# A change to a kernel

A Trainium2 kernel in raw Bass for eight cores. Each change is traced through the code before it is run; then its result is given, and at the end why.

## The inputs

From the reference program:

~~~python
D_MODEL = 1024
BATCH = 8
SEQ = 2048
DEPTH = 1
DEC_BATCH = 128
DEC_SEQ = 8
PAST_LEN = 16384
POOL_WINDOWS = (2, 4, 8, 16)
N_POOL_GROUPS = len(POOL_WINDOWS)
POOL_GROUP = D_MODEL // 8
D_POOL = N_POOL_GROUPS * POOL_GROUP
POOL_BUF = max(POOL_WINDOWS) - 1
HEAD_DIM = 128
D_HGRN = D_MODEL
N_HEADS = D_HGRN // HEAD_DIM
CHUNK = 64
D_FF = ((8 * D_MODEL // 3 + 255) // 256) * 256
D_IN = D_POOL + 4 * D_HGRN + 2 * D_MODEL
ALPHA = (2.0 * DEPTH) ** 0.25
BETA = (8.0 * DEPTH) ** -0.25
LN_EPS = 1e-5
RMS_EPS = 1e-6
def setup_inputs(seed: int = 0) -> dict:
    key = jax.random.key(seed)
    ks = jax.random.split(key, 24)
    nrm = lambda k, shape, s: jax.random.normal(k, shape, jnp.float32) * s
    Dl = DEPTH
    return {
        "x_prompt": nrm(ks[0], (BATCH, SEQ, D_MODEL), 1.0),
        "x_sample": nrm(ks[1], (DEC_BATCH, DEC_SEQ, D_MODEL), 1.0),
        "state_pool": nrm(ks[2], (Dl, DEC_BATCH, POOL_BUF, D_POOL), 1.0),
        "state_hgrn": nrm(ks[3], (Dl, DEC_BATCH, N_HEADS, HEAD_DIM, HEAD_DIM), 0.5),
        "c_prompt": nrm(ks[4], (BATCH, D_MODEL), 1.0),
        "c_sample": nrm(ks[5], (DEC_BATCH, D_MODEL), 1.0),
        "w_ada": nrm(ks[6], (Dl, D_MODEL, 6 * D_MODEL), 0.5 * D_MODEL ** -0.5),
        "b_ada": nrm(ks[7], (Dl, 6 * D_MODEL), 0.01),
        "w_in": nrm(ks[8], (Dl, D_MODEL, D_IN), D_MODEL ** -0.5),
        "w_pool_grp": nrm(ks[9], (Dl, N_POOL_GROUPS, POOL_GROUP, POOL_GROUP), POOL_GROUP ** -0.5),
        "pool_scale": 1.0 + nrm(ks[10], (Dl, D_POOL), 0.1),
        "lb_logits": nrm(ks[11], (Dl + 1, D_HGRN), 0.1),
        "hgrn_norm_w": 1.0 + nrm(ks[12], (Dl, D_HGRN), 0.1),
        "w_a": nrm(ks[13], (Dl, D_POOL, D_MODEL), BETA * D_POOL ** -0.5),
        "w_b": nrm(ks[14], (Dl, D_HGRN, D_MODEL), BETA * D_HGRN ** -0.5),
        "w_out": nrm(ks[15], (Dl, D_MODEL, D_MODEL), BETA * D_MODEL ** -0.5),
        "ln1_g": 1.0 + nrm(ks[16], (Dl, D_MODEL), 0.1),
        "ln1_b": nrm(ks[17], (Dl, D_MODEL), 0.01),
        "w_gate": nrm(ks[18], (Dl, D_MODEL, D_FF), D_MODEL ** -0.5),
        "w_up": nrm(ks[19], (Dl, D_MODEL, D_FF), D_MODEL ** -0.5),
        "w_down": nrm(ks[20], (Dl, D_FF, D_MODEL), BETA * D_FF ** -0.5),
        "ln2_g": 1.0 + nrm(ks[21], (Dl, D_MODEL), 0.1),
        "ln2_b": nrm(ks[22], (Dl, D_MODEL), 0.01),
    }
~~~

## The kernel

This version passes the check below. Parts that the changes do not touch are left out, as marked.

~~~python
import numpy as np
from contextlib import ExitStack
import concourse.bass as bass
import concourse.mybir as mybir
from concourse.bass_utils import run_bass_kernel_spmd
F32 = mybir.dt.float32
BF16 = mybir.dt.bfloat16
I32 = mybir.dt.int32
AF = mybir.ActivationFunctionType
ALU = mybir.AluOpType
ALPHA = 2.0 ** 0.25
LN_EPS = 1e-5
# ... lines 13 to 15 left out
NT = 2176
NWB = 6
NSTG = 3
NCONS = 1104
TILES = [(0, 512), (512, 512), (1024, 512), (1536, 512), (2048, 128)]
def build_nc():
    nc = bass.Bass("TRN2", target_bir_lowering=False)
    din = lambda n, s: nc.dram_tensor(n, list(s), F32, kind="ExternalInput").ap()
    dout = lambda n, s: nc.dram_tensor(n, list(s), F32, kind="ExternalOutput").ap()
# ... lines 25 to 37 left out
    d_spT = din("spT", [128, 4, 16, 15])
    d_shg = din("shg", [16, 8, 128, 128])
    o_yT = dout("yT", [128, 8, NT])
    o_zpp = dout("zpp", [128, 4, 15])
# ... lines 42 to 46 left out
    with es:
        ARENA_F = 53200
        arena = es.enter_context(nc.sbuf_tensor("arena", [128, ARENA_F], F32))
        apos = [0]
        def carve_at(off, nel, dt):
            nb = nel * (2 if dt == BF16 else 4)
            assert off % 4 == 0 and off + nb <= ARENA_F * 4, "arena overflow"
            a = arena[:, off // 4:(off + nb + 3) // 4]
            return a.bitcast(BF16)[:, :nel] if dt == BF16 else a
        def carve(nel, dt):
            off = apos[0]
            apos[0] += (nel * (2 if dt == BF16 else 4) + 63) // 64 * 64
            return carve_at(off, nel, dt)
        v3 = lambda a, n0: a.rearrange("p (a b) -> p a b", a=n0)
        s3 = lambda a: a.rearrange("p (a b) -> p a b", a=16)
        CONS = carve(NCONS, F32)
        SMALL = carve(64, F32)
# ... lines 64 to 71 left out
        WPG = v3(carve(512, BF16), 4)
        Z32 = carve(128, F32)
# ... lines 74 to 76 left out
        WBF = [carve(2048, BF16) for _ in range(NWB)]
# ... lines 78 to 81 left out
        UT = v3(carve(8 * NT, BF16), 8)
        HT = UT
        yhg_off = apos[0]
        YHG = v3(carve(8 * NT, BF16), 8)
# ... lines 86 to 106 left out
        SBF = [v3(carve(8 * 128, BF16), 8) for _ in range(3)]
        NHP = [carve(128, F32) for _ in range(2)]
        RS = [carve(17, F32) for _ in range(2)]
# ... lines 110 to 112 left out
        RSB = [v3(carve(36, BF16), 2) for _ in range(2)]
        h_end = apos[0]
        XIN = [v3(carve_at(yhg_off + i * 16384, 4096, F32), 8) for i in range(2)]
        WPGS = carve_at(yhg_off, 512, F32)
        apos[0] = g_off
# ... lines 118 to 136 stand in the diff
        TS1 = carve_at(x2_off + 12288 + 8192, 1024, F32)
        late_off = yhg_off + 64 * 1024
        AT, S_off = [], late_off + 12 * 1024
        for u in range(22):
            row = []
            for ti in range(4):
                if u >= 6:
                    off = yhg_off + (16 * ti + u - 6) * 1024
                elif u >= 4:
                    off = late_off + (4 + 2 * ti + u - 4) * 1024
                elif ti == 3:
# ... lines 148 to 157 left out
        WD = [carve_at(x2_off + 12288 + i * 2816, 1408, BF16) for i in range(4)]
# ... lines 159 to 168 left out
        INVC = v3(CONS[:, 400:464], 4)
        E64, E8 = CONS[:, 464:976], CONS[:, 976:1104]
        PSC = SMALL[:, 0:4]
# ... lines 172 to 174 left out
        PS = [es.enter_context(nc.psum_tensor("PS%d" % i, [128, 512], F32)) for i in range(8)]
# ... lines 176 to 179 left out
        units, UI = [], {}
# ... lines 181 to 212 left out
        wslot = lambda w: WBF[w % NWB] if w < wd0 else WD[w - wd0]
        HJ = [(h, t) for h in range(8) for t in range(5)]
        NJ = len(HJ)
# ... lines 216 to 232 left out
        def ring(kind, i, sem, v):
            RI[(kind, i)] = len(RO)
            RO.append((kind, i))
            RC.append((sem, v))
# ... lines 237 to 241 left out
        for it in range(NJ + LAGY + 1):
# ... lines 243 to 249 left out
            if 0 <= it - LAGY < NJ:
                ring("rb", it - LAGY, "y", it - LAGY + 1)
            if it < NJ and it % 5 == 4:
# ... lines 253 to 255 left out
        freed = {}
        for i in range(24):
            freed[UI[("ada", i)]] = ("mod", i + 1)
        for h in range(8):
            freed[UI[("q", h)]] = ("pg", 5 * h + 5)
# ... lines 261 to 269 stand in the diff
        FO += [(u, ti) for u in (2, 3) for ti in range(3)] + [(u, 3) for u in range(4)] + [(u, 4) for u in range(4)]
        FSTEP = {}
        for f, o in enumerate((19, 22, 27, 30, 40, 40, 41, 42, 43, 44, 45, 46, 47, 48, 49, 50)):
            FSTEP.setdefault(o, []).append(f)
# ... lines 274 to 277 left out
        FPREV, before = [], {}
        for f in range(110):
            FPREV.append(before.get(FSET[f]))
            before[FSET[f]] = f
            freed[UI[("gu", FO[f][0])]] = ("ff", 2 * f + 2)
        names = ["cst", "sml", "ctl", "bad", "wpl", "setup", "sct", "wpgc", "co", "mod", "modt", "modx", "cast", "xi0", "xi1", "u", "us",
                 "pf", "pq", "pg", "pv", "ktt", "att", "kv", "po", "rs", "rb",
# ... lines 285 to 291 stand in the diff
        s = {n: es.enter_context(nc.semaphore(n)) for n in names}
        LAGS = {0: (3, 6, 4, 7), 1: (1, 3, 2, 4)}
        def ln_steps(which, kind):
            lp, lb, ls, lq = LAGS[which]
            at = {}
            for ti in range(5):
                if kind == "pair":
                    for k in range(8):
                        at.setdefault(8 * ti + k + lp, []).append(("pair", ti, k))
                    at.setdefault(8 * ti + 7 + lb, []).append(("bcast", ti, 0))
                if kind == "dve":
# ... lines 303 to 313 left out
        def _(e):
            def unit_ready(w):
                e.wait_ge(s["cast"], w + 1)
# ... lines 317 to 322 left out
            def mm8(out, wv, col, act, c0, n, sem, kc=8):
                for k in range(kc):
                    i = e.matmul(out, lhsT=wv[:, k, col:col + 128], rhs=act[:, k, c0:c0 + n], start=k == 0, stop=k == kc - 1)
                i.then_inc(sem, 1)
            def mods(i):
# ... lines 328 to 330 left out
                bk = rbank("mod", i)
# ... lines 332 to 335 left out
            def scores(i):
# ... lines 337 to 339 left out
                if i:
                    e.wait_ge(s["kc"], i)
# ... lines 342 to 354 left out
            def states(i):
                h, t = HJ[i]
                e.wait_ge(s["kc"], i + 1)
                e.wait_ge(s["vt"], i + 1)
                if i:
                    e.wait_ge(s["st"], ST0[i])
                    if h:
                        e.wait_ge(s["sa"], 4 * h)
# ... lines 363 to 366 left out
                else:
                    e.wait_ge(s["vx"], h + 1)
                    for g in range(4):
                        if g >= 2:
                            e.wait_ge(s["sa"], 4 * h + g - 1)
                        e.matmul(PS[5 + g % 2][:, :], lhsT=KTT[g * 32:(g + 1) * 32, 0, :], rhs=VX[g * 32:(g + 1) * 32, :, :],
                                 start=True, stop=True).then_inc(s["kv"], 1)
            def outs(i):
# ... lines 375 to 377 left out
                if i:
                    e.wait_ge(s["t1"], i)
                    e.wait_ge(s["os"], i)
# ... lines 381 to 397 left out
            def sums(i):
                nt = TILES[HJ[i][1]][1] // 128
                e.wait_ge(s["os"], i + 1)
# ... lines 401 to 405 left out
            def spread(i):
                h, t = HJ[i]
                nt = TILES[t][1] // 128
                bk = rbank("rb", i)
                e.wait_ge(s["nv"], 15 * (h + 1))
                for ti in range(nt):
# ... lines 412 to 417 stand in the diff
                mods(i)
            def decay_in(i):
                h, t = HJ[i]
                c0, n = TILES[t]
                bk = rbank("f", i)
                unit_ready(UI[("q", h)])
                if h == 0:
                    e.wait_ge(s["u"], t + 1)
                mm8(bk[:, :n], v3(wslot(UI[("q", h)]), 8), 128, UT, c0, n, s["pf"])
            decay_in(0)
            for it in range(NJ + LAGY + 1):
# ... lines 429 to 440 left out
                if i < NJ:
                    bk = rbank("g", i)
# ... lines 443 to 446 left out
                if i < NJ:
                    bk = rbank("v", i)
                    for ti in range(n // 128):
                        for k in range(8):
                            m = e.matmul(bk[:, ti * 128:(ti + 1) * 128], lhsT=UT[:, k, c0 + ti * 128:c0 + (ti + 1) * 128], rhs=vo[:, k, 0:128], start=k == 0, stop=k == 7)
                    m.then_inc(s["pv"], 1)
                if 0 <= it - 2 < NJ:
                    sums(it - 2)
                if 0 <= it - LAGY < NJ:
                    spread(it - LAGY)
# ... lines 457 to 496 stand in the diff
                if kind == "pair":
                    m = 8 * c + k
                    ring_ = RBD if which else RBQ
                    if k == 0 and c:
                        e.wait_ge(s["lnv"], c)
                    for z_ in range(2):
                        e.wait_ge(s["rbq"], 2 * m + 1 + z_)
                        for tt in range(nt):
                            i = e.matmul(PS[4][:, 4 * z_ + tt:4 * z_ + tt + 1], lhsT=ring_[2 * (m % 4) + z_][:, tt * 128:(tt + 1) * 128], rhs=ONESB[:, 0:1], start=k == 0 and z_ == 0 and tt == 0, stop=k == 7 and z_ == 1 and tt == nt - 1)
# ... lines 506 to 527 left out
            e.wait_ge(s["mrg"], 40)
# ... lines 529 to 562 left out
        def _(e):
            done = [0]
            def cast_to(w1):
                while done[0] <= min(w1, NU - 1):
                    w = done[0]
                    done[0] += 1
                    nel = units[w][1]
                    e.wait_ge(s["stg%d" % stg_slot[w]], 16 * stg_cnt[w])
                    if NWB <= w < wd0:
                        sem, v = freed[w - NWB]
                        e.wait_ge(s[sem], v)
                    if w >= wd0 + 4:
                        e.wait_ge(s["ff"], 220)
                    e.activation(out=wslot(w)[:, :nel], in_=STG[stg_slot[w]][:, :nel], func=AF.Copy).then_inc(s["cast"], 1)
            def copy_kt(i):
# ... lines 578 to 582 left out
                e.activation(out=KTT[:, :nt, :], in_=pkb[:, :nt, :], func=AF.Copy).then_inc(s["kc"], 1)
            def squares(i):
# ... lines 585 to 588 left out
                e.activation(out=OSQ[:, :n], in_=PS[7][:, :n], func=AF.Square).then_inc(s["os"], 1)
            def state_copies(i):
                h, t = HJ[i]
                if t < 4:
                    for z_ in range(2):
                        e.wait_ge(s["st"], ST0[i] + 4 * z_ + 4)
                        if i >= 2:
                            e.wait_ge(s["po"], i - 1)
                        e.activation(out=SBF[NP[i] % 3][:, 4 * z_:4 * z_ + 4, :], in_=SH[:, 4 * z_:4 * z_ + 4, :], func=AF.Copy).then_inc(s["sb"], 1)
                    if t == 3:
                        if h >= 2:
                            e.wait_ge(s["nps"], 16 * (h - 1))
                        e.activation(out=NHP[h % 2], in_=SH[:, 7, :], func=AF.Identity, scale=C1[:, h:h + 1]).then_inc(s["np"], 1)
            e.wait_ge(s["wpl"], 16)
            e.activation(out=WPG, in_=v3(WPGS, 4), func=AF.Copy).then_inc(s["wpgc"], 1)
# ... lines 604 to 606 left out
            e.activation(out=TMP8, in_=TMP8, func=AF.Tanh, scale=0.5).then_inc(s["sct"], 1)
# ... lines 608 to 610 left out
            def decay_f(i):
# ... lines 612 to 616 left out
                e.activation(out=FA[i % 2][:, :n], in_=PS[RI[("f", i)] % NRING][:, :n], func=AF.Tanh, scale=0.5).then_inc(s["th"], 1)
# ... lines 618 to 620 left out
                e.activation(out=FF[i % 2][:, :n], in_=FA[i % 2][:, :n], func=AF.Identity, scale=C1[:, h:h + 1], bias=C0[:, h:h + 1]).then_inc(s["fa"], 1)
            decay_f(0)
            for it in range(NJ + 2):
# ... lines 624 to 646 left out
                if i < NJ:
# ... lines 648 to 652 left out
                    e.activation(out=VT[i % 3][:, :n // 128, :], in_=v3(PS[RI[("v", i)] % NRING][:, :n], n // 128), func=AF.Copy, scale=-1.0).then_inc(s["vt"], 1)
                    if t == 3:
                        e.wait_ge(s["s0l"], 16 * (h + 1))
                        if h:
                            e.wait_ge(s["po"], 5 * h)
# ... lines 658 to 694 stand in the diff
                X = XD[ti] if which else XR[ti % 3]
                if kind == "pair":
                    m = 8 * c + k
                    ring_ = RBD if which else RBQ
# ... lines 699 to 701 left out
                    e.activation(out=ring_[2 * (m % 4)][:, :n], in_=X[:, k, :n], func=AF.Copy).then_inc(s["rbq"], 1)
# ... lines 703 to 705 left out
                for kk in (2 * k, 2 * k + 1):
                    if which:
                        e.activation(out=X[:, kk, :n], in_=X[:, kk, :n], func=AF.Identity, scale=LG2[:, kk:kk + 1], bias=LB2[:, kk:kk + 1]).then_inc(s["yl"], 1)
                    elif ti < 4:
                        e.activation(out=HT[:, kk, TILES[ti][0]:TILES[ti][0] + n], in_=X[:, kk, :n], func=AF.Identity, scale=GS[:, kk:kk + 1], bias=BS[:, kk:kk + 1]).then_inc(s["ht"], 1)
            def gate(f):
                n = TILES[FO[f][1]][1]
                e.wait_ge(s["ff"], 2 * f + 1)
                if f >= 2:
# ... lines 715 to 721 stand in the diff
                for part in steps.get(o, []):
                    ln_part(0, part)
                if o in (2, 4):
                    cast_to(UI[("gu", o // 2 - 1)])
                if o == 39:
                    cast_to(UI[("gu", 3)])
                if o in (41, 43):
                    cast_to(UI[("gu", o // 2 - 16)])
# ... lines 730 to 744 left out
        def _(e):
            TT = lambda out, in0, in1, op: e.tensor_tensor(out=out, in0=in0, in1=in1, op=op)
            STT = lambda out, in0, sc, in1, op0, op1: e.scalar_tensor_tensor(out=out, in0=in0, scalar=sc, in1=in1, op0=op0, op1=op1)
# ... lines 748 to 752 left out
            def seq(i):
                i.then_inc(s["dv"], 1)
                nseq[0] += 1
            def seq_wait():
                e.wait_ge(s["dv"], nseq[0])
            def mods(i):
                e.wait_ge(s["mod"], i + 1)
                TT(MODT[:, 2 * i:2 * i + 2, :], v3(PS[RI[("mod", i)] % NRING][:, 0:34], 2), BADAT[:, 2 * i:2 * i + 2].unsqueeze(2).to_broadcast([128, 2, 17]), ALU.add).then_inc(s["modt"], 1)
            def phase1(t):
# ... lines 762 to 768 left out
                else:
                    xs = X[:, :, 0:128]
                    seq(TT(x8(xs), x8(xs), mrow8(8), ALU.mult))
                    seq_wait()
                    TT(x8(UT[:, :, c0:c0 + n]), x8(xs), mrow8(0), ALU.add).then_inc(s["u"], 1)
            def mask(i):
# ... lines 775 to 781 left out
                TT(AM[i % 2][:, :nt, :], v3(PS[3][:, :n], nt), MK.unsqueeze(1).to_broadcast([128, nt, 128]), ALU.mult).then_inc(s["am"], 1)
            def decay(i):
# ... lines 784 to 789 left out
                if i >= 2:
                    e.wait_ge(s["st"], ST0[i - 1])
# ... lines 792 to 804 left out
                STT(QD[i % 3][:, :n], QS[i % 2][:, :n], C1[:, h:h + 1], P[:, :n], ALU.mult, ALU.mult).then_inc(s["qd"], 1)
# ... lines 806 to 808 left out
                STT(KT[i % 2][:, :n], FA[i % 2][:, :n], -1.0, RR[:, :n], ALU.add, ALU.mult).then_inc(s["kt"], 1)
                if t == 4:
                    if h:
                        e.wait_ge(s["po"], i - 4)
                    TT(QX, QS[i % 2][:, :n], P[:, :n], ALU.mult).then_inc(s["qx"], 1)
            def states(i):
                h, t = HJ[i]
                if t < 4:
                    e.wait_ge(s["kv"], KV0[i] + 8)
                    for c in range(8):
                        if ST0[i] + c:
                            e.wait_ge(s["st"], ST0[i] + c)
# ... lines 821 to 825 left out
                        STT(SH[:, c, :], src, PP[i % 2][:, c * 64 + 63:c * 64 + 64], PS[5 + c % 2][:, (c // 2) * 128:(c // 2 + 1) * 128], ALU.mult, ALU.add).then_inc(s["st"], 1)
                        next(root[0], None)
                else:
                    for g in range(4):
                        e.wait_ge(s["kv"], KV0[i] + g + 1)
                        e.wait_ge(s["s0p"], h + 1)
                        STT(S0[:, g * 4:(g + 1) * 4, :], v3(PS[5 + g % 2][:, :], 4), C1[:, h:h + 1], S0[:, g * 4:(g + 1) * 4, :], ALU.mult, ALU.add).then_inc(s["sa"], 1)
            def gated(i):
                h, t = HJ[i]
                c0, n = TILES[t]
                e.wait_ge(s["os"], i + 1)
                e.wait_ge(s["sg"], i + 1)
                STT(T1[h % 2][:, c0:c0 + n], PS[7][:, :n], NW2[:, h:h + 1], SG[i % 3][:, :n], ALU.mult, ALU.mult).then_inc(s["t1"], 1)
            def row_sums(i):
# ... lines 840 to 842 left out
                TS(RS[h % 2][:, 4 * t:4 * t + nt], PS[4][:, 256:256 + nt], 128.0 * RMS_EPS, None, ALU.add).then_inc(s["rsc"], 1)
            def rsqrt_head(h):
# ... lines 845 to 850 left out
                TS(RY.bitcast(I32), RY.bitcast(I32), -1, 0x5f3759df, ALU.mult, ALU.add).then_inc(nw, 1)
# ... lines 852 to 855 left out
                for _ in range(3):
                    e.wait_ge(nw, v)
                    TT(RT, RY, RY, ALU.mult).then_inc(nw, 1)
                    yield
                    e.wait_ge(nw, v + 1)
                    TT(RT, RT, RH, ALU.mult).then_inc(nw, 1)
                    yield
                    e.wait_ge(nw, v + 2)
                    STT(RY, RT, 1.5, RY, ALU.add, ALU.mult).then_inc(nw, 1)
# ... lines 865 to 872 left out
                TT(RT, RY, B[:, 0, 0:17], ALU.subtract).then_inc(nw, 1)
# ... lines 874 to 877 left out
            def normed(i):
# ... lines 879 to 882 left out
                TT(YHG[:, h, c0:c0 + n], T1[h % 2][:, c0:c0 + n], PS[RI[("rb", i)] % NRING][:, :n], ALU.mult).then_inc(s["y"], 1)
# ... lines 884 to 888 left out
            e.memset(Z32, 0.0).then_inc(s["setup"], 1)
# ... lines 890 to 893 left out
            TT(TMP8, SMALL[:, 4:12], SMALL[:, 12:20], ALU.subtract).then_inc(s["co"], 1)
            e.wait_ge(s["sct"], 2)
            TS(C0, TMP8, 0.25, 0.75, ALU.mult, ALU.add).then_inc(s["co"], 1)
            TS(C1, TMP8, -0.25, 0.25, ALU.mult, ALU.add).then_inc(s["co"], 1)
# ... lines 898 to 902 left out
            TS(MODT[:, 8:16, :], MODT[:, 8:16, :], 1.0, None, ALU.add).then_inc(s["modx"], 1)
# ... lines 904 to 931 left out
            TS(MODT[:, 32:40, :], MODT[:, 32:40, :], 1.0, None, ALU.add).then_inc(s["modx"], 1)
# ... lines 933 to 936 left out
            TT(gcol(GS), gcol(LG1), MODT[:, 32:40, 0:1], ALU.mult).then_inc(s["modx"], 1)
            seq(TT(gcol(BS), gcol(LB1), MODT[:, 32:40, 0:1], ALU.mult))
            seq_wait()
            TT(gcol(BS), gcol(BS), MODT[:, 24:32, 0:1], ALU.add).then_inc(s["modx"], 1)
            e.wait_ge(s["y"], NJ)
            e.wait_ge(s["sb"], SB0[NJ])
# ... lines 943 to 995 stand in the diff
                nt = n // 128
                X = XD[ti] if which else XR[ti % 3]
                mean, rstd = LNC[:, 0:nt], LNC[:, 4:4 + nt]
                msq, var, hx, lo = [LNC[:, 8 + 8 * a_:8 + 8 * a_ + nt] for a_ in range(4)]
                if kind == "small":
                    e.wait_ge(s["lns"], 8 * c + 8)
                    seq(TS(mean, PS[4][:, 0:nt], 1.0 / 1024, None, ALU.mult))
                    seq_wait()
                    seq(TT(msq, mean, mean, ALU.mult))
                    seq_wait()
                    STT(var, PS[4][:, 4:4 + nt], 1.0 / 1024, msq, ALU.mult, ALU.subtract).then_inc(s["lnv"], 1)
                    e.wait_ge(s["lnv"], c + 1)
                    seq(TS(var, var, EPS2, None, ALU.add))
                    seq_wait()
                    seq(TS(rstd.bitcast(I32), var.bitcast(I32), 1, None, ALU.arith_shift_right))
                    seq_wait()
                    seq(TS(rstd.bitcast(I32), rstd.bitcast(I32), -1, 0x5f3759df, ALU.mult, ALU.add))
                    seq(TS(hx, var, -0.5, None, ALU.mult))
                    for _ in range(3):
                        seq_wait()
                        seq(TT(msq, rstd, rstd, ALU.mult))
                        seq_wait()
                        seq(TT(msq, msq, hx, ALU.mult))
                        seq_wait()
                        seq(STT(rstd, msq, 1.5, rstd, ALU.add, ALU.mult))
                    seq_wait()
# ... lines 1022 to 1025 left out
                    seq_wait()
                    seq(TT(L, V, SPL[:, 0, :], ALU.subtract))
                    seq_wait()
                    seq(e.tensor_copy(out=SPL[:, 1, :], in_=L))
                    seq_wait()
                    seq(TT(L, L, SPL[:, 1, :], ALU.subtract))
                    seq_wait()
# ... lines 1033 to 1037 left out
                TT(xs, xs, PS[6][:, :n].unsqueeze(1).to_broadcast([128, 2, n]), ALU.subtract).then_inc(s["lnm"], 1)
                e.wait_ge(s["lnm"], 4 * c + q + 1)
                TT(xs, xs, PS[7][:, :n].unsqueeze(1).to_broadcast([128, 2, n]), ALU.mult).then_inc(s["lnx"], 1)
                if which == 0 and ti == 4 and q == 3:
# ... lines 1042 to 1045 left out
                    seq_wait()
                    TT(x8(HT[:, :, 2048:2176]), x8(T8), mrow8(24), ALU.add).then_inc(s["ht"], 8)
            def evict(which, o):
# ... lines 1049 to 1058 left out
                if ti < 4:
                    STT(X[:, j, :n], PS[o % (4 if which else 2)][:, :n], mcol(pk + j), X[:, j, :n], ALU.mult, ALU.add).then_inc(sem, 1)
                else:
# ... lines 1062 to 1065 left out
                    seq_wait()
                    TT(X[:, j, :n], t_, X[:, j, :n], ALU.add).then_inc(sem, 1)
            LNTS = Z32
            e.wait_ge(s["modx"], 6)
            e.wait_ge(s["mrg"], 40)
            def gate_mul(f):
# ... lines 1072 to 1075 left out
                TT(AT[u][ti], TF[f % 2][:, :n], PS[2 * FSET[f] + 1][:, :n], ALU.mult).then_inc(s["at"], 1)
# ... lines 1077 to 1095 left out
        def _(e):
            for i in range(NJ):
# ... lines 1098 to 1115 left out
                else:
                    if t < 2:
                        w = UI[("ada", 8 + 2 * h + t)]
                    else:
                        w = UI[("qv"[t - 2], h + 1)] if h < 7 else UI[("pool", t - 2)]
                    sem, v = freed[w - NWB]
                    e.wait_ge(s["stg%d" % stg_slot[w]], 16 * stg_cnt[w])
# ... lines 1123 to 1132 stand in the diff
                for k in range(8):
                    e.wait_ge(s["lnx"], 4 * ti + k // 2 + 1)
                    if ti < 4:
                        e.wait_ge(s["ht"], 8 * ti + k + 1)
                    e.tensor_scalar(out=X[:, k, :n], in0=X[:, k, :n], scalar1=LG1[:, k:k + 1], scalar2=LB1[:, k:k + 1], op0=ALU.mult, op1=ALU.add).then_inc(s["xa"], 1)
        @block.sync
        def _(e):
            issued = [0]
            def load_to(w1):
                while issued[0] <= min(w1, NU - 1):
                    w = issued[0]
                    issued[0] += 1
                    src, nel = units[w]
                    if last_in[w] is not None:
                        e.wait_ge(s["cast"], last_in[w] + 1)
                    e.dma_start(out=STG[stg_slot[w]][:, :nel], in_=src).then_inc(s["stg%d" % stg_slot[w]], 16)
# ... lines 1149 to 1153 left out
            def head_out(h):
                e.wait_ge(s["np"], h + 1)
                e.dma_start(out=o_nhp[h], in_=NHP[h % 2]).then_inc(s["nps"], 16)
                e.wait_ge(s["sa"], 4 * h + 4)
                e.dma_start(out=o_nhs[:, h].rearrange("n k v -> k n v"), in_=S0).then_inc(s["s0s"], 16)
# ... lines 1159 to 1171 left out
            for h in range(8):
                if h:
                    head_out(h - 1)
                    e.wait_ge(s["s0s"], 16 * h)
                else:
                    load_xin(4)
                e.dma_start(out=S0, in_=d_shg[:, h].rearrange("n k v -> k n v")).then_inc(s["s0l"], 16)
                load_to(UI[("q", h + 2)] if h < 6 else (UI[("pool", 0)] if h == 6 else UI[("ma", 0)]))
# ... lines 1180 to 1191 stand in the diff
                e.dma_start(out=XR[ti % 3][:, :, 0:n], in_=d_xT[:, :, c0:c0 + n]).then_inc(s["xr%d" % (ti % 3)], 16)
            def spill(ti):
                c0, n = TILES[ti]
# ... lines 1195 to 1198 left out
            e.wait_ge(s["mg"], 160)
# ... lines 1200 to 1228 left out
            e.wait_ge(s["s0s"], 16 * 8)
            e.wait_ge(s["zpo"], 64)
            e.wait_ge(s["zso"], 64)
# ... lines 1232 to 1238 left out
def prep_inputs(x_prompt, x_sample, state_pool, state_hgrn, c_prompt, c_sample,
# ... lines 1240 to 1245 left out
    w_pool_grp, pool_scale, lb_logits, hgrn_norm_w = f(w_pool_grp)[0], f(pool_scale)[0], f(lb_logits), f(hgrn_norm_w)[0]
# ... lines 1247 to 1283 left out
    for g in range(4):
        wdw = 2 << g
# ... lines 1286 to 1328 left out
~~~

## The check

Each version is built for the chip and then run in the instruction-level simulator with its race detector on. The run must end, and the outputs must be finite and agree with the reference within bounds. A version can fail by a data race, a semaphore race, a deadlock, NaN or inf, wrong values, a read of memory that it has not written, or a refusal by the build. The simulator fills memory that was never written with NaN and refuses most reads of bytes that still belong to an earlier tile. The race detector takes semaphore waits and drains, with what follows from them, as order. Queue order serves between TensorE's matmuls and transposes, except in the row-tile case below; on another engine it does not order a compute instruction's write after an earlier compute instruction's read, whatever the distance. It also counts as data races, when nothing orders them, two engines on one PSUM bank and 32-partition quadrant, reads included; two matmuls from different row tiles of one tiling mode into one bank and quadrant; and two Pool instructions in which different Q7 cores both read or both write the same 16 partitions, the cores being counted from each operand's start partition. A wait on an engine's compute instruction covers its earlier compute instructions. Most reads of SBUF or PSUM bytes last written under another tensor's name are refused, padding included.

## Change 1, to the kernel above

~~~diff
--- before.py
+++ after.py
@@ -118,19 +118,18 @@
         YPOOL = v3(carve(4 * NT, BF16), 4)
         mrg_off = apos[0]
         MRG = v3(carve(8 * NT, BF16), 8)
-        PA, PB = [carve_at(mrg_off + i * 8448, 2064, F32) for i in range(2)]
+        TB = [carve_at(mrg_off + (4 + 2 * j) * 2 * NT, NT, F32) for j in range(2)]
         m_off = apos[0]
-        ZP = [carve(2064, F32) for _ in range(2)]
-        MT = [carve(NT, BF16) for _ in range(2)]
+        TA = [carve(512, F32) for _ in range(4)]
+        tm_off = apos[0]
+        ZP = [carve(528, F32) for _ in range(3)]
+        PA, PB = [carve(528, F32) for _ in range(2)]
+        MT = [carve(512, BF16) for _ in range(4)]
         ZPS = [v3(carve(16 * 24, F32), 16) for _ in range(2)]
-        PAS = v3(carve_at(mrg_off + 2 * 8448, 16 * 24, F32), 16)
-        PBS = v3(carve_at(mrg_off + 2 * 8448 + 1536, 16 * 24, F32), 16)
-        T16 = carve_at(mrg_off + 2 * 8448 + 3072, 16, F32)
+        PAS, PBS = [v3(carve(16 * 24, F32), 16) for _ in range(2)]
+        T16 = carve(16, F32)
         m_end = apos[0]
-        apos[0] = m_off
-        TA = [carve(512, F32) for _ in range(4)]
-        TM = [carve(512, F32) for _ in range(2)]
-        m_end = max(m_end, apos[0])
+        TM = [carve_at(tm_off + i * 2048, 512, F32) for i in range(4)]
         x2_off = mrg_off + 34816
         XR = [v3(carve_at(yhg_off, 4096, F32), 8), v3(carve_at(yhg_off + 16384, 4096, F32), 8), v3(carve_at(g_off, 4096, F32), 8)]
         RBQ = [carve_at(x2_off + 12288 + i * 1024, 512, BF16) for i in range(8)]
@@ -261,9 +260,24 @@
             freed[UI[("v", h)]] = ("pv", 5 * h + 5)
         for i in range(2):
             freed[UI[("pool", i)]] = ("z", 10 * (i + 1))
-        for j in range(8):
-            freed[UI[("ma", j)]] = ("mg", 4 * 5 * (j + 1))
-            freed[UI[("mb", j)]] = ("mg", 4 * 5 * (j + 1))
+        HQ = [("b", j, ti) for j in range(2) for ti in range(5)] + [("a", j, ti) for j in range(2) for ti in range(5)]
+        HQ += [(ab, j, ti) for j in range(2, 8) for ti in range(5) for ab in "ab"]
+        HX = {key: x for x, key in enumerate(HQ)}
+        HPAIR = [[(0, 1), (2, 7)][x % 2] for x in range(10)] + [[(0, 1), (2, 3), (4, 5), (6, 7)][x % 4] for x in range(10, 80)]
+        for x, (ab, j, ti) in enumerate(HQ):
+            freed[UI[("m" + ab, j)]] = ("mg", 2 * x + 2)
+        zb = [("z", q) for q in range(8)] + [("h", 0), ("z", 8), ("z", 9), ("z", 10), ("h", 1), ("z", 11), ("z", 12), ("h", 2), ("z", 13)]
+        zb += [("z", 14), ("z", 15), ("h", 3), ("z", 16), ("h", 4), ("z", 17), ("h", 5), ("z", 18), ("z", 19)] + [("h", x) for x in range(6, 10)]
+        ZB, ypos = [], {zb.index(("z", min(19, y + 4 + y // 10))): y for y in range(13)}
+        ypos.update({zb.index(("z", 19)): 13, zb.index(("h", 6)): 14, zb.index(("h", 7)): 16, zb.index(("h", 8)): 17, zb.index(("h", 9)): 19})
+        yn = 0
+        for k, st in enumerate(zb):
+            ZB.append(st)
+            while k in ypos and yn <= ypos[k]:
+                ZB.append(("y", yn))
+                yn += 1
+        assert yn == 20
+        NZD = 4
         for u in range(4):
             freed[UI[("wo", u)]] = ("out", 40)
         FO = [(u, ti) for ti in range(2) for u in range(2)] + [(0, 2), (1, 2)]
@@ -285,7 +299,7 @@
                  "th", "fa", "qs", "kc", "sg", "os", "vt", "sb", "s0b", "np",
                  "pp", "rr", "rp", "kt", "qd", "qx", "am", "st", "sa", "t1", "nv", "y", "rsc",
                  "q2", "vx", "s0p", "s0l", "s0s", "nps",
-                 "z", "zc", "za", "mt", "yp", "ypa", "zs", "zsl", "zpo", "zso", "dv",
+                 "z", "zc", "za", "mt", "yp", "ypa", "zs", "zsl0", "zsl1", "zpo", "zso", "dv",
                  "mg", "ta", "tm", "mrg", "out", "xo", "rbq", "lns", "lnv", "lnc", "lnb", "lnm", "lnx", "ht", "xa", "xsp",
                  "xr0", "xr1", "xr2", "ff", "fs", "at", "dn", "xd", "xl0", "xl1", "xl2", "xl3", "xl4", "yl", "yst"]
         names += ["stg%d" % i for i in range(NSTG)]
@@ -412,6 +426,36 @@
                     for q in range(2):
                         m = e.matmul(bk[:, ti * 128:(ti + 1) * 128], lhsT=RSB[h % 2][:, q, 4 * t + ti:4 * t + ti + 1].to_broadcast([128, 128]), rhs=IDB, start=q == 0, stop=q == 1)
                 m.then_inc(s["rb"], 1)
+            def pool_in(q):
+                g, (c0, n) = q // 5, TILES[q % 5]
+                w = UI[("pool", g // 2)]
+                unit_ready(w)
+                if q < 2:
+                    e.wait_ge(s["sa"], 32)
+                else:
+                    e.wait_ge(s["za"], q - 1)
+                mm8(PS[5 + q % 2][:, :n], v3(wslot(w), 8), (g % 2) * 128, UT, c0, n, s["z"])
+            def pool_out(y):
+                g, (c0, n) = y // 5, TILES[y % 5]
+                e.wait_ge(s["mt"], y + 1)
+                if y >= 2:
+                    e.wait_ge(s["ypa"], y - 1)
+                e.matmul(PS[3 + y % 2][:, :n], lhsT=WPG[:, g, :], rhs=MT[y % 4][:, :n], start=True, stop=True).then_inc(s["yp"], 1)
+            def half(x):
+                ab, j, ti = HQ[x]
+                c0, n = TILES[ti]
+                bp, bg = HPAIR[x]
+                before = [y for y in range(x) if set(HPAIR[y]) & {bp, bg}]
+                if before:
+                    e.wait_ge(s["tm"], before[-1] + 1)
+                unit_ready(UI[("m" + ab, j)])
+                u = wslot(UI[("m" + ab, j)])
+                if ab == "a":
+                    mm8(PS[bp][:, :n], v3(u[:, 0:512], 4), 0, YPOOL, c0, n, s["mg"], kc=4)
+                    mm8(PS[bg][:, :n], v3(u[:, 512:1536], 8), 0, UT, c0, n, s["mg"])
+                else:
+                    mm8(PS[bp][:, :n], v3(u[:, 0:1024], 8), 0, YHG, c0, n, s["mg"])
+                    mm8(PS[bg][:, :n], v3(u[:, 1024:2048], 8), 0, UT, c0, n, s["mg"])
             e.wait_ge(s["setup"], 5)
             e.wait_ge(s["sct"], 1)
             for i in range(8):
@@ -457,40 +501,22 @@
                 if i < NJ and t == 4:
                     mods(8 + 2 * h)
                     mods(9 + 2 * h)
-            e.wait_ge(s["y"], NJ)
+                if NJ + 2 <= it < NJ + 2 + NZD:
+                    pool_in(it - NJ - 2)
             e.wait_ge(s["modt"], 24)
-            def mix(g):
-                for ti, (c0, n) in enumerate(TILES):
-                    y = 5 * g + ti
-                    e.wait_ge(s["mt"], y + 1)
-                    if y >= 4:
-                        e.wait_ge(s["ypa"], y - 3)
-                    e.matmul(PS[4 + y % 4][:, :n], lhsT=WPG[:, g, :], rhs=MT[g % 2][:, c0:c0 + n], start=True, stop=True).then_inc(s["yp"], 1)
-            for g in range(4):
-                w = UI[("pool", g // 2)]
-                unit_ready(w)
-                pw = v3(wslot(w), 8)
-                for ti, (c0, n) in enumerate(TILES):
-                    q = 5 * g + ti
-                    if q >= 4:
-                        e.wait_ge(s["za"], q - 3)
-                    mm8(PS[q % 4][:, :n], pw, (g % 2) * 128, UT, c0, n, s["z"])
-                if g:
-                    mix(g - 1)
-            mix(3)
+            for kind, x in ZB:
+                if kind == "z" and x >= NZD:
+                    pool_in(x)
+                elif kind == "y":
+                    pool_out(x)
+                elif kind == "h":
+                    if x == 0:
+                        e.wait_ge(s["y"], NJ)
+                    half(x)
             e.wait_ge(s["za"], 20)
             e.wait_ge(s["ypa"], 20)
-            for m in range(40):
-                j, (c0, n) = m // 5, TILES[m % 5]
-                bk = 4 * (m % 2)
-                if m >= 2:
-                    e.wait_ge(s["tm"], 2 * m - 2)
-                unit_ready(UI[("mb", j)])
-                ua, ub = wslot(UI[("ma", j)]), wslot(UI[("mb", j)])
-                mm8(PS[bk][:, :n], v3(ua[:, 0:512], 4), 0, YPOOL, c0, n, s["mg"], kc=4)
-                mm8(PS[bk + 1][:, :n], v3(ua[:, 512:1536], 8), 0, UT, c0, n, s["mg"])
-                mm8(PS[bk + 2][:, :n], v3(ub[:, 0:1024], 8), 0, YHG, c0, n, s["mg"])
-                mm8(PS[bk + 3][:, :n], v3(ub[:, 1024:2048], 8), 0, UT, c0, n, s["mg"])
+            for x in range(10, 80):
+                half(x)
             def ln_part(which, part):
                 kind, ti, k = part
                 c, nt = 5 * which + ti, TILES[ti][1] // 128
@@ -658,37 +684,53 @@
                         e.activation(out=S0B, in_=S0, func=AF.Copy).then_inc(s["s0b"], 1)
             done[0] = UI[("ma", 0)]
             e.wait_ge(s["cast"], UI[("ma", 0)])
-            cast_to(UI[("mb", 0)])
-            for g in range(4):
-                for ti, (c0, n) in enumerate(TILES):
-                    q = 5 * g + ti
+            cast_to(UI[("ma", 0)])
+            def pool_evict(q):
+                g, ti = q // 5, q % 5
+                n = TILES[ti][1]
+                zi = 4 * g + ti
+                if ti < 4:
+                    if zi >= 3:
+                        e.wait_ge(s["mt"], 5 * ((zi - 3) // 4) + (zi - 3) % 4 + 1)
+                        if zi % 4 == 2:
+                            e.wait_ge(s["zpo"], 16 * ((zi - 3) // 4 + 1))
+                    hist = ZP[(zi - 1) % 3][:, 512:528] if ti else Z32[:, 0:16]
+                    if ti:
+                        e.wait_ge(s["za"], q)
+                    e.activation(out=ZP[zi % 3][:, 0:16], in_=hist, func=AF.Copy).then_inc(s["zc"], 1)
                     e.wait_ge(s["z"], q + 1)
-                    if ti < 4:
-                        if ti == 0:
-                            e.wait_ge(s["zc"], g + 1)
-                        e.activation(out=ZP[g % 2][:, 16 + c0:16 + c0 + n], in_=PS[q % 4][:, :n], func=AF.Copy).then_inc(s["za"], 1)
-                    else:
-                        e.wait_ge(s["zsl"], 16 * (g + 1))
-                        e.activation(out=ZPS[g % 2][:, :, 16:24], in_=s3(PS[q % 4][:, 0:128]), func=AF.Copy).then_inc(s["za"], 1)
-                for gg in ([g - 1] if g else []) + ([3] if g == 3 else []):
-                    for ti, (c0, n) in enumerate(TILES):
-                        y = 5 * gg + ti
-                        e.wait_ge(s["yp"], y + 1)
-                        e.activation(out=YPOOL[:, gg, c0:c0 + n], in_=PS[4 + y % 4][:, :n], func=AF.Identity, scale=PSC[:, gg:gg + 1]).then_inc(s["ypa"], 1)
-            e.wait_ge(s["mt"], 20)
-            e.wait_ge(s["zpo"], 64)
-            e.wait_ge(s["zso"], 64)
-            e.wait_ge(s["yp"], 20)
-            for m in range(40):
-                j, (c0, n) = m // 5, TILES[m % 5]
-                bk = 4 * (m % 2)
-                for z_ in range(2):
-                    e.wait_ge(s["mg"], 4 * m + 2 + 2 * z_)
-                    if m >= 2:
-                        e.wait_ge(s["tm"], 2 * (m - 2) + 1 + z_)
-                    e.activation(out=TA[2 * (m % 2) + z_][:, :n], in_=PS[bk + 1 + 2 * z_][:, :n], func=AF.Tanh, scale=0.5).then_inc(s["ta"], 1)
-                if m % 5 in (1, 3):
-                    cast_to(UI[("ma" if m % 5 == 1 else "mb", j + 1)] if j < 7 else UI[("wo", 1 + 2 * (m % 5 == 3))])
+                    e.activation(out=ZP[zi % 3][:, 16:16 + n], in_=PS[5 + q % 2][:, :n], func=AF.Copy).then_inc(s["za"], 1)
+                else:
+                    e.wait_ge(s["z"], q + 1)
+                    e.wait_ge(s["zsl%d" % (g % 2)], 16 * (g // 2 + 1))
+                    e.activation(out=ZPS[g % 2][:, :, 16:24], in_=s3(PS[5 + q % 2][:, 0:128]), func=AF.Copy).then_inc(s["za"], 1)
+            def pool_scale(y):
+                g, (c0, n) = y // 5, TILES[y % 5]
+                e.wait_ge(s["yp"], y + 1)
+                e.activation(out=YPOOL[:, g, c0:c0 + n], in_=PS[3 + y % 2][:, :n], func=AF.Identity, scale=PSC[:, g:g + 1]).then_inc(s["ypa"], 1)
+            def half(x):
+                n = TILES[HQ[x][2]][1]
+                e.wait_ge(s["mg"], 2 * x + 2)
+                if x >= 4:
+                    e.wait_ge(s["tm"], x - 3)
+                e.activation(out=TA[x % 4][:, :n], in_=PS[HPAIR[x][1]][:, :n], func=AF.Tanh, scale=0.5).then_inc(s["ta"], 1)
+            e.wait_ge(s["os"], NJ)
+            for k, (kind, x) in enumerate(ZB):
+                if kind == "z":
+                    pool_evict(x)
+                    if x in (2, 4, 6):
+                        cast_to(UI[("mb", 0)] + x // 2 - 1)
+                elif kind == "y":
+                    pool_scale(x)
+                else:
+                    half(x)
+            for x in range(10, 80):
+                half(x)
+                ab, j, ti = HQ[x]
+                if x in (11, 13):
+                    cast_to(UI[("ma", 2)] + (x == 13))
+                if j >= 2 and ab == "a" and ti in (1, 3):
+                    cast_to(UI[("ma" if ti == 1 else "mb", j + 1)] if j < 7 else UI[("wo", 1 + 2 * (ti == 3))])
             def ln_part(which, part):
                 kind, ti, k = part
                 c, n = 5 * which + ti, TILES[ti][1]
@@ -715,7 +757,6 @@
                     e.wait_ge(s["at"], f - 1)
                 e.activation(out=TF[f % 2][:, :n], in_=PS[2 * FSET[f]][:, :n], func=AF.Silu).then_inc(s["fs"], 1)
             e.wait_ge(s["mrg"], 40)
-            e.wait_ge(s["mg"], 160)
             e.wait_ge(s["modx"], 6)
             steps = ln_steps(0, "act")
             for o in range(51):
@@ -943,53 +984,65 @@
             e.wait_ge(s["np"], 8)
             e.wait_ge(s["nps"], 16 * 8)
             e.wait_ge(s["s0s"], 16 * 8)
-            for g in range(4):
+            for i in range(2):
+                e.memset(ZPS[i], 0.0).then_inc(s["zs"], 1)
+            def pool_windows(y):
+                g, ti = y // 5, y % 5
+                n = TILES[ti][1]
                 wdw = 2 << g
-                Z, ZS = ZP[g % 2], ZPS[g % 2]
-                if g >= 2:
-                    e.wait_ge(s["zso"], 16 * (g - 1))
-                    e.wait_ge(s["zpo"], 16 * (g - 1))
-                    e.wait_ge(s["mt"], 5 * (g - 1))
-                e.memset(ZS, 0.0).then_inc(s["zs"], 1)
-                e.memset(Z[:, 0:16], 0.0).then_inc(s["zc"], 1)
-                e.wait_ge(s["za"], 5 * g + 4)
-                e.wait_ge(s["zc"], g + 1)
-                cur = Z
+                e.wait_ge(s["za"], y + 1)
+                M = MT[y % 4]
+                cur = ZPS[g % 2] if ti == 4 else ZP[(4 * g + ti) % 3]
+                Z = cur
                 for j in range(g + 1):
                     sh = 1 << j
-                    nx = PA if j % 2 == 0 else PB
-                    seq_wait()
-                    if g and j == 0:
-                        e.wait_ge(s["mt"], 5 * g)
-                    seq(TT(nx[:, 2 * sh - 1:2064], cur[:, 2 * sh - 1:2064], cur[:, sh - 1:2064 - sh], ALU.add))
+                    if ti == 4:
+                        nx = PAS if j % 2 == 0 else PBS
+                        seq_wait()
+                        seq(TT(nx[:, :, 2 * sh - 1:24], cur[:, :, 2 * sh - 1:24], cur[:, :, sh - 1:24 - sh], ALU.add))
+                    else:
+                        nx = PA if j % 2 == 0 else PB
+                        seq_wait()
+                        if j == 0 and y:
+                            e.wait_ge(s["mt"], y)
+                        seq(TT(nx[:, 2 * sh - 1:528], cur[:, 2 * sh - 1:528], cur[:, sh - 1:528 - sh], ALU.add))
                     cur = nx
                 seq_wait()
-                if g >= 2:
-                    e.wait_ge(s["yp"], 5 * (g - 1))
-                seq(STT(MT[g % 2][:, 0:2048], cur[:, 16:2064], 1.0 / wdw, Z[:, 16:2064], ALU.mult, ALU.subtract))
-                seq(TT(T16, cur[:, 16:32], INVC[:, g, :], ALU.mult))
-                seq_wait()
-                TT(MT[g % 2][:, 0:16], T16, Z[:, 16:32], ALU.subtract).then_inc(s["mt"], 4)
-                cur = ZS
-                e.wait_ge(s["za"], 5 * g + 5)
-                for j in range(g + 1):
-                    sh = 1 << j
-                    nx = PAS if j % 2 == 0 else PBS
+                if y >= 4:
+                    e.wait_ge(s["yp"], y - 3)
+                if ti == 4:
+                    STT(s3(M[:, 0:128]), cur[:, :, 16:24], 1.0 / wdw, Z[:, :, 16:24], ALU.mult, ALU.subtract).then_inc(s["mt"], 1)
+                    return
+                i = STT(M, cur[:, 16:528], 1.0 / wdw, Z[:, 16:528], ALU.mult, ALU.subtract)
+                if ti == 0:
+                    seq(i)
+                    seq(TT(T16, cur[:, 16:32], INVC[:, g, :], ALU.mult))
                     seq_wait()
-                    seq(TT(nx[:, :, 2 * sh - 1:24], cur[:, :, 2 * sh - 1:24], cur[:, :, sh - 1:24 - sh], ALU.add))
-                    cur = nx
-                seq_wait()
-                STT(s3(MT[g % 2][:, 2048:2176]), cur[:, :, 16:24], 1.0 / wdw, ZS[:, :, 16:24], ALU.mult, ALU.subtract).then_inc(s["mt"], 1)
+                    i = TT(M[:, 0:16], T16, Z[:, 16:32], ALU.subtract)
+                i.then_inc(s["mt"], 1)
+            def half(x):
+                ab, j, ti = HQ[x]
+                c0, n = TILES[ti]
+                e.wait_ge(s["ta"], x + 1)
+                e.wait_ge(s["mg"], 2 * x + 2)
+                out = TB[j][:, c0:c0 + n] if x < 10 else TM[x % 4][:, :n]
+                if 10 <= x < 20:
+                    if x >= 14:
+                        e.wait_ge(s["mrg"], x - 13)
+                elif x >= 20:
+                    e.wait_ge(s["mrg"], 8 + x - 20 if x < 24 else 10 + (x - 24) // 2 + 1)
+                STT(out, TA[x % 4][:, :n], 1.0, PS[HPAIR[x][0]][:, :n], ALU.add, ALU.mult).then_inc(s["tm"], 1)
+            for kind, x in ZB:
+                if kind == "y":
+                    continue
+                if kind == "z":
+                    pool_windows(x)
+                else:
+                    half(x)
             e.wait_ge(s["mt"], 20)
-            for m in range(40):
-                j, (c0, n) = m // 5, TILES[m % 5]
-                bk = 4 * (m % 2)
-                for z_ in range(2):
-                    e.wait_ge(s["ta"], 2 * m + 1 + z_)
-                    e.wait_ge(s["mg"], 4 * m + 1 + 2 * z_)
-                    if m:
-                        e.wait_ge(s["mrg"], m)
-                    STT(TM[z_][:, :n], TA[2 * (m % 2) + z_][:, :n], 1.0, PS[bk + 2 * z_][:, :n], ALU.add, ALU.mult).then_inc(s["tm"], 1)
+            e.wait_ge(s["zpo"], 64)
+            for x in range(10, 80):
+                half(x)
             def ln_part(which, part):
                 kind, ti, q = part
                 c, n = 5 * which + ti, TILES[ti][1]
@@ -1123,10 +1176,16 @@
                     e.wait_ge(s["cast"], w)
                     e.wait_ge(s[sem], v)
                     e.tensor_copy(out=wslot(w), in_=STG[stg_slot[w]]).then_inc(s["cast"], 1)
-            for m in range(40):
-                j, (c0, n) = m // 5, TILES[m % 5]
-                e.wait_ge(s["tm"], 2 * m + 2)
-                e.tensor_tensor(out=MRG[:, j, c0:c0 + n], in0=TM[0][:, :n], in1=TM[1][:, :n], op=ALU.add).then_inc(s["mrg"], 1)
+            e.wait_ge(s["s0s"], 16 * 8)
+            for x in range(10, 80):
+                ab, j, ti = HQ[x]
+                c0, n = TILES[ti]
+                if j < 2:
+                    e.wait_ge(s["tm"], x + 1)
+                    e.tensor_tensor(out=MRG[:, j, c0:c0 + n], in0=TM[x % 4][:, :n], in1=TB[j][:, c0:c0 + n], op=ALU.add).then_inc(s["mrg"], 1)
+                elif ab == "b":
+                    e.wait_ge(s["tm"], x + 1)
+                    e.tensor_tensor(out=MRG[:, j, c0:c0 + n], in0=TM[(x - 1) % 4][:, :n], in1=TM[x % 4][:, :n], op=ALU.add).then_inc(s["mrg"], 1)
             for ti in range(5):
                 n = TILES[ti][1]
                 X = XR[ti % 3]
@@ -1180,12 +1239,21 @@
             head_out(7)
             load_to(UI[("mb", 1)])
             e.wait_ge(s["s0s"], 16 * 8)
+            def load_hist(g):
+                e.dma_start(out=ZPS[g % 2][:, :, 1:16], in_=d_spT[:, g]).then_inc(s["zsl%d" % (g % 2)], 16)
+            e.wait_ge(s["zs"], 2)
+            load_hist(0)
+            load_hist(1)
             for g in range(4):
-                e.wait_ge(s["zs"], g + 1)
-                e.dma_start(out=ZPS[g % 2][:, :, 1:16], in_=d_spT[:, g]).then_inc(s["zsl"], 16)
+                e.wait_ge(s["za"], 5 * g + 4)
+                e.dma_start(out=o_zpp[:, g, :], in_=ZP[(4 * g + 3) % 3][:, 513:528]).then_inc(s["zpo"], 16)
                 e.wait_ge(s["za"], 5 * g + 5)
-                e.dma_start(out=o_zpp[:, g, :], in_=ZP[g % 2][:, 2049:2064]).then_inc(s["zpo"], 16)
                 e.dma_start(out=o_zps[:, g], in_=ZPS[g % 2][:, :, 9:24]).then_inc(s["zso"], 16)
+                if g < 2:
+                    e.wait_ge(s["zso"], 16 * (g + 1))
+                    e.wait_ge(s["mt"], 5 * g + 5)
+                    load_hist(g + 2)
+                    load_to(UI[("mb", 1)] + g)
             load_to(UI[("gu", 1)])
             def load_xr(ti):
                 c0, n = TILES[ti]
~~~

### Trace

1. Hunks in order.
 - Layout: PA/PB shrink to 528 and leave MRG. TB[0..1] go over MRG rows 4..7. TA, three ZP, four MT, ZPS, PAS/PBS and T16 are carved from m_off. TM becomes four tiles at tm_off.
 - Schedule: HQ (80 halves), HPAIR banks, new `freed` values on mg, ZB order, NZD=4. zsl splits into zsl0/zsl1.
 - PE: pool_in (PS5/6), pool_out (PS3/4), half.
 - Scalar: evicts, history copies (zc), TA[x%4]; the waits on zc, mt 20, zpo 64, zso 64 and yp 20 go, and later mg 160.
 - Vector: two ZPS memsets, pool_windows, half into TB or TM.
 - Pool: 40 adds with TB or a TM pair. Sync: history loads and output DMAs.

2. Are all of z 0..3 issued? They sit at it = 42..45 in `range(NJ + LAGY + 1)`, which needs LAGY ≥ 5. LAGY is not printed. `spread(5h)` waits `nv >= 15*(h+1)`, a head total needing sums(5h+4), issued at it = 5h+6. A LAGY below 6 would already have stalled the passing kernel, so all four are issued.

3. PSUM. pool_in(0) waits sa 32, so Vector has finished with PS5/6; pool_in(q) waits za q-1, the evict of q-2. pool_out(y) needs mt y+1, which Vector gives after its PS3/PS4 reads, and ypa y-1. Half 0 waits y 40 before PS0/1, and half 1 uses PS2/7 after it. x=10 takes (4,5) after za 20 and ypa 20; x=11 takes (6,7) after tm 10; x=12 takes (0,1) after tm 9; x=79 takes (6,7) after tm 76. Since tm follows ta, each such wait covers both readers.

4. Deadlock in ZB? windows(17) waits yp 14, which is pool_out(13), placed after z19. PE reaches z19 with za 18, from evict(17), which needs mt 14 and zpo 48. Sync gives zpo 48 after za 14. Half 5 between needs tm 4, already past. windows(18) needs pool_out(14), after h6, whose tm 5 is earlier. windows(19) needs pool_out(15), after h7, which needs tm 6; Vector does h5 after windows(17). No cycle appears.

5. Casts. ma2 and mb2 reuse the pool slots (z 10, z 20) if the hidden unit order is the one the loads suggest; they are cast at x = 11 and 13, after z 20. ma3 waits mg 30 from (a,0,4), x=14, and is cast at x=22. The sync queue loads ma2 in trip g=1 and the rest after the loop. No stall follows from these numbers.

6. ZP reuse. evict of zi ≥ 3 waits mt for zi-3. For zi=4 (q=5) ZP[1] is overwritten; its history read was in evict(2), and Scalar's own `wait_ge(s["za"], q)` at q=3 covers it. zpp reads zi=3 in ZP[0]; zi=6 waits zpo 16. Windows read columns from 2^(g+1)-1 ≤ 15 on, all written.

7. ZPS contents. The memsets come before `wait_ge(s["zs"], 2)`. The reload for g+2 waits zso 16(g+1) and mt 5g+5, and evict(14) waits zsl0 32. Two loads in flight have separate semaphores.

8. TM, TB and the merge. x=14 waits mrg 1, x=19 waits mrg 6, x=20 waits mrg 8 (needs 7), x=23 waits mrg 11, which needs tm 22, x=24 waits mrg 11. These suffice without a cycle. MRG rows 4..7 overwrite TB on the Pool engine; its tm waits follow Vector's mrg waits past 10, so the TB reads are ordered. The total is 10 + 30 = 40.

9. First ZP writes. Scalar used to wait zc, which followed Vector's y, nps and s0s waits. Now evicts 0..2 write ZP after os 40, without those waits. ZP starts at g_off + 17408 + 34816 + 8192 = g_off + 60416. Which head-phase buffer lies there is in left-out lines, so an overlap with S0, NHP or T1 cannot be shown.

10. Removed `e.wait_ge(s["zso"], 64)`. Who now waits for the last two `o_zps` DMAs before ZPS is overwritten? From m_off: TA 8192, ZP 3 × 2112 = 6336, PA/PB 4224, MT 4096, so ZPS[0] is at 22848..24384 and ZPS[1] at 24384..25920. As x2_off = mrg_off + 34816 and MRG is 8 × 2176 × 2 = 34816, x2_off equals m_off.

11. Later tenants. RBQ ends at 20480, clear of ZPS. WD[3] is at 12288 + 3 × 2816 = 20736, to 23552: it covers 704 bytes of ZPS[0]. TS1 is at 20480..24576 and covers all ZPS[0] and 192 bytes of ZPS[1]. WD is written by Scalar's `e.activation(out=wslot(w)[:, :nel]`, with waits on stg and, for later units, ff.

12. Does something else order it? Sync waits zso only to 32, under `if g < 2`. Vector waits zpo 64, a different DMA's semaphore; Pool waits s0s. The printed zso 64 wait is near the end of the sync program and orders only what sync does next. The zso reads for g=2 and g=3 are issued before the WD loads, but the Trainium skill's DMA page says completion is not FIFO per issuing engine, so a stg or zpo wait does not prove those reads finished. Left-out lines of the unchanged tail could hold an earlier zso wait; no other is printed.

13. Weighing. The schedule, banks, counts and values hold up. The fault found is the unordered pair of the g=2 ZPS[0] output DMA read and the later write to those bytes; it needs no unlucky timing for a happens-before detector. The early ZP write is a second possible race, met sooner if a buffer still in use lies there. Both have the same kind. The forecast is a data race, with doubt from the left-out lines.

Verdict before the run: it fails with a data race (chance of passing: 36 in 100).

### Result

The version passed the check. It also gave the right result on a Trainium2 chip.

## Why change 1 passed

A near version failed with a data race:

~~~text
RaceCondition: Single-core race (core 0)
WRITE(arena) without proper synchronization with prior op READ(arena) that updates zpo to 64, but this WRITE only waited on zpo >= 48. The prior op is SDMA packets on HWDGE queue of SP (qSPDynamicHW) engines 0,1,2,3,4,5,6,7,8,9,10,11,12,13,14,15 (#83 on engine 0).
Prior Instruction I-17625 :  SP DMACopy out=[dt.float32@zpp_set+45:[[60, 128], [1, 15]]] in=[dt.float32@arena_set+48241:[[53200, 128], [1, 15]]] queue=qSPDynamicHW mode=Copy oob_is_err=True cce_op=AluOpType.bypass single_packet=False ant_dge_precooked=True  update:S[zpo]+=16
[cut]
~~~

From that version to this one:

~~~diff
--- before.py
+++ after.py
@@ -1041,4 +1041,5 @@
                     half(x)
             e.wait_ge(s["mt"], 20)
+            e.wait_ge(s["zpo"], 64)
             for x in range(10, 80):
                 half(x)
~~~

The riskiest overlap is `TM = [carve_at(tm_off + i * 2048, 512, F32) for i in range(4)]` on `ZP`. Each ZP tile takes 2112 bytes, so TM[1], at bytes 2048 to 4095, covers the end of ZP[0].

Sync's last zpp DMA (g=3) reads `ZP[(4 * g + 3) % 3][:, 513:528]`, which is ZP[0], bytes 2052 to 2111. Vector's `half(13)` is the first write of TM[1]. Its ta and mg waits concern matmuls and tanh, not that DMA.

The new `e.wait_ge(s["zpo"], 64)` stands before `half(10)` and holds Vector until all four zpp DMAs have finished. The neighbouring `e.wait_ge(s["mt"], 20)` covers the window reads of ZP.

The near version lacks only the zpo line. Its message names a read from arena+48241, which puts ZP[0] at 47728, and a count of 64, so it is the g=3 DMA. The 48 it did find fits Scalar's wait at zi=14: 16 * (11 // 4 + 1). The writer's name is cut; it is likely `half(13)`. In the kernel before the change TM also lay over ZP, and Scalar's removed `e.wait_ge(s["zpo"], 64)` stood ahead of its first `ta`, for which Vector waited. The near version on a chip: not run.

The trace in hindsight. Step 12 went wrong. It held that "a stg or zpo wait does not prove those reads finished", citing that completion is not FIFO per issuing engine. The Trainium skill's page on DMA also says that, within one queue of one SDMA engine, a later descriptor's completion guarantees that earlier ones have finished reading. The zps DMAs only read ZPS. The WD loads come later on the same SP queue, and the cast waits `16 * stg_cnt[w]`. If both use all 16 engines, which is likely, that wait closes the WD overlap. The run reported no race there; what the detector credited is not shown.

Step 8 counted mrg for TM but never set TM against ZP, though step 1 noted that TM sits at tm_off. Step 6 stopped at zpo 16 and did not follow the g=3 read. It also misstated the window reads: with sh = 1 the first add reads ZP from column 0, and 2^(g+1)-1 is only where the final sums begin; all those columns are written, so nothing turned on it. Step 12 dismissed zpo 64 as another DMA's semaphore, yet it closes the nearest hazard. Step 9's early ZP write stayed open; the passing run reported no race from it.

To carry over. When scratch tiles are laid over tiles that a DMA still reads, find the last such read and the first overlapping write, and check for the full count of that DMA's semaphore or a later same-queue completion on the same engines.
